# A change to a kernel

A Trainium2 kernel in Tile. Each change is traced through the code before it is run; then its result is given, and at the end why.

## The inputs

From the reference program:

~~~python
D_MODEL = 1024
BATCH = 1
SEQ = 2048
DEPTH = 1
DEC_BATCH = 8
DEC_SEQ = 1
PAST_LEN = 4096
PAGE_SIZE = 128
N_HEADS = 8
N_KV_HEADS = 2
HEAD_DIM = 64
ATTN_WIDTH = N_HEADS * HEAD_DIM
KV_WIDTH = N_KV_HEADS * HEAD_DIM
WINDOW = 128
BLOCK = 128
ROPE_THETA = 10000.0
ATTN_SCALE = HEAD_DIM ** -0.5
CONV_CH = D_MODEL - ATTN_WIDTH
CONV_K = 31
MIX_WIDTH = ATTN_WIDTH + CONV_CH
Q_END = ATTN_WIDTH
K_END = Q_END + KV_WIDTH
V_END = K_END + KV_WIDTH
IN_COLS = V_END + 2 * CONV_CH
D_FF = 2816
FFN_CONV_K = 3
PLE_DIM = 256
EPS = 1e-6
NEG_INF = -1e30
kernel_name = 'hymba_swa_sink_conformer_convffn_step'
_first_inputs = setup_inputs
_narrow_inputs = setup_inputs
~~~

The reference program's inputs, by name, type and shape:

~~~text
x_prompt: float32 [1, 2048, 1024]
x_sample: float32 [8, 1, 1024]
state_attn_k: float32 [1, 8, 128, 2, 64]
state_attn_v: float32 [1, 8, 128, 2, 64]
state_conv: float32 [1, 8, 30, 512]
state_ffn_conv: float32 [1, 8, 2, 2816]
p_prompt: float32 [1, 1, 2048, 256]
p_sample: float32 [1, 8, 1, 256]
norm_mix_g: float32 [1, 1024]
w_in: float32 [1, 1024, 1792]
q_norm_g: float32 [1, 64]
k_norm_g: float32 [1, 64]
attn_sinks: float32 [1, 8]
conv_w: float32 [1, 31, 512]
conv_b: float32 [1, 512]
conv_ln_g: float32 [1, 512]
conv_ln_b: float32 [1, 512]
w_out: float32 [1, 1024, 1024]
norm_ffn_g: float32 [1, 1024]
w_ffn_in: float32 [1, 1024, 5632]
ffn_conv_w: float32 [1, 3, 2816]
ffn_conv_b: float32 [1, 2816]
w_ffn_out: float32 [1, 2816, 1024]
norm_ple_g: float32 [1, 1024]
w_ple_gate: float32 [1, 1024, 1024]
w_ple_proj: float32 [1, 256, 1024]
~~~

## The kernel

This version passes the check below. Parts that the changes do not touch are left out, as marked.

~~~python
from contextlib import ExitStack
import concourse.bass as bass
import concourse.tile as tile
from concourse import mybir
from concourse._compat import with_exitstack
F32 = mybir.dt.float32
F32R = mybir.dt.float32r
BF16 = mybir.dt.bfloat16
AF = mybir.ActivationFunctionType
ALU = mybir.AluOpType
AX = mybir.AxisListType
PS = bass.MemoryType.PSUM
DR = bass.MemoryType.DRAM
DM = 1024
KD = 8
SEQ = 2048
NDEC = 8
HALF = 1024
QT = 512
# ... lines 20 to 23 left out
DFF = 2816
NF = DFF // 128
# ... lines 26 to 28 left out
def hybrid_layer_kernel(ctx: ExitStack, tc: tile.TileContext, I, O):
    nc = tc.nc
    DV, AC, GP, PE, SY = nc.vector, nc.scalar, nc.gpsimd, nc.tensor, nc.sync
# ... lines 32 to 39 left out
    def pool(name, bufs=1, side="left", space=None, reuse="tile"):
        kw = {"space": space} if space is not None else {"side": side}
# ... lines 42 to 44 left out
    const, _ = ctx.enter_context(tc.tile_pool(name="const", bufs=1, side="left")), None
    dram = ctx.enter_context(tc.tile_pool(name="dram", bufs=1, space=DR))
    mixd = [dram.tile([DM, HALF], F32, name="mixA"), dram.tile([DM, HALF + NDEC], F32, name="mixB")]
    glud = [dram.tile([CC, 30 + QT + (NDEC if q == 3 else 0)], F32, name=f"glud{q}") for q in range(4)]
    hd = [[dram.tile([128, HALF + NDEC], F32, name=f"h{i}_{m}") for m in range(KD)] for i in range(2)]
    actd = [dram.tile([128, HALF + NDEC], F32, name=f"actd{f}") for f in range(NF)]
    decd = dram.tile([NDEC, QKV], F32, name="decd")
    agd = [dram.tile([128, 2, 1024], F32, name=f"agd{i}") for i in range(8)]
    mixo = [dram.tile([2, CC, HALF], F32, name=f"mixo{i}") for i in range(2)]
# ... lines 54 to 56 left out
    def cload(name, shape, src):
        t = const.tile(shape, F32, name=name)
        SY.dma_start(t, src)
        return t
    w_pool, _ = ctx.enter_context(tc.tile_pool(name="wst", bufs=2, side="left")), None
    w4 = {}
    class W:
# ... lines 64 to 69 left out
        def add(src, keep=None, first=True):
            W.seq.append(("raw", src, keep) if first else ("hl", keep, None))
        @staticmethod
        def add_pair(g, u):
            W.seq.append(("raw", g, None))
            W.seq.append(("sum", u, None))
            W.seq.append(("a22", None, None))
        @staticmethod
        def load_to(n):
            while W.nload < min(n, len(W.seq)):
                kind, src, _ = W.seq[W.nload]
                if kind in ("raw", "sum"):
                    r = w_pool.tile([128, 1024], F32, tag="raw", bufs=2, name="raw")
                    dst = r.rearrange("p (k n) -> p k n", k=src.shape[1]) if len(src.shape) == 3 else r
                    SY.dma_start(dst, src)
# ... lines 85 to 90 left out
        def topup(ahead=3):
            late, W.stores = W.stores, []
            W.load_to(W.nuse + 2)
            while W.nsplit < min(W.nuse + ahead, len(W.seq)):
                i = W.nsplit
                kind, src, dst = W.seq[i]
                W.load_to(i + 1)
                if kind == "hl":
                    hl = W.whl()
                    SY.dma_start(hl.bitcast(F32), src)
                elif kind == "raw":
                    hl = W.whl()
                    r = W.raws.pop(i)
                    hilo(hl[:, 0], hl[:, 1], r)
                    if dst is not None:
                        W.stores.append((dst, hl))
                    if i + 1 < len(W.seq) and W.seq[i + 1][0] == "sum":
                        W.g = r
                elif kind == "sum":
                    g, u = W.g, W.raws.pop(i)
                    W.g, W.u = None, u
                    a11, a12, a21, a22 = g[:, :512], g[:, 512:], u[:, :512], u[:, 512:]
                    t = w4["pool"].tile([128, 512], F32, tag="s1f", bufs=1, name="s1f")
                    DV.tensor_tensor(t, a21, a22, op=ALU.add)
                    DV.tensor_tensor(a21, a11, a21, op=ALU.subtract)
                    DV.tensor_tensor(a11, t, a11, op=ALU.subtract)
                    DV.tensor_tensor(a12, a12, a11, op=ALU.subtract)
                    s24, s31 = W.whl(), W.whl()
                    hilo(s24[:, 0], s24[:, 1], g)
                    hilo(s31[:, 0, 512:], s31[:, 1, 512:], t)
                    hilo(s31[:, 0, :512], s31[:, 1, :512], a21)
                    hl = (s24, s31)
                else:
                    hl = w4["pool"].tile([128, 2, 512], F32R, tag="w4", bufs=1, name="w4")
                    hilo(hl[:, 0], hl[:, 1], W.u[:, 512:])
                    W.u = None
                W.hls[i] = hl
                W.nsplit += 1
                W.load_to(W.nsplit + 2)
            for dst, hl in late:
                SY.dma_start(dst, hl.bitcast(F32))
        @staticmethod
        def get(k=0):
            assert W.nuse + k in W.hls
            return W.hls[W.nuse + k]
        @staticmethod
        def done(n=1):
            for _ in range(n):
                W.hls.pop(W.nuse)
                W.nuse += 1
    def col(src, c0):
        return src[:, :, c0:c0 + 128]
# ... lines 143 to 146 left out
    for _ in range(2):
        for m in range(KD):
            W.add(col(w_out, m * 128))
    OUTP = [[(0, 512), (512, 512)], [(0, 384), (384, 384), (768, 264)]]
    for half in range(2):
        if half:
            for _ in range(2):
                for m in range(KD):
                    W.add(col(w_out, m * 128))
        for f in range(NF):
            W.add_pair(col(w_ffi, f * 128), col(w_ffi, DFF + f * 128))
        for _ in OUTP[half]:
            for mg in range(2):
                for f in range(0, NF, 2):
                    W.add(w_ffo[f * 128:(f + 2) * 128, mg * 512:(mg + 1) * 512].rearrange("(a p) n -> p a n", p=128))
    for _ in range(4):
        for m in range(KD):
            W.add(col(w_gate, m * 128))
    def mm3(ps, wh, wl, xh, xl, first, last, more=False):
        PE.matmul(ps, wh, xh, start=first, stop=False, skip_group_check=more)
        PE.matmul(ps, wh, xl, start=False, stop=False, skip_group_check=more)
        PE.matmul(ps, wl, xh, start=False, stop=last, skip_group_check=more)
    def mm_tile(ps, hl, R, o, n):
        for k in range(KD):
            mm3(ps, hl[:, 0, k * 128:(k + 1) * 128], hl[:, 1, k * 128:(k + 1) * 128],
                R[k][:, 0, o:o + n], R[k][:, 1, o:o + n], k == 0, k == KD - 1)
    def mm_prod(ps, hl, c0, R, o, n, first):
        for k in range(4):
            w = slice(c0 + k * 128, c0 + (k + 1) * 128)
            mm3(ps, hl[:, 0, w], hl[:, 1, w], R[k][:, 0, o:o + n], R[k][:, 1, o:o + n],
                first and k == 0, k == 3, more=not first)
# ... lines 178 to 183 stand in the diff
    ident = const.tile([128, 128], F32, name="ident")
    neghalf = const.tile([128, 16], F32, name="neghalf")
    GP.memset(neghalf, -0.5)
    ones = const.tile([128, 1], F32, name="ones")
    GP.memset(ones, 1.0)
    oinv = const.tile([128, 128], F32, name="oinv")
    GP.memset(oinv, 1.0 / CC)
    gains = const.tile([128, 3, KD], F32, name="gains")
    cvec = const.tile([128, 4, CK + 3], F32, name="cvec")
    t_p = ctx.enter_context(tc.tile_pool(name="tmp", bufs=2, side="left"))
    conv_p = ctx.enter_context(tc.tile_pool(name="conv", bufs=2, side="right"))
    at_p, at_st = pool("attn")
    for tg, n, bf in (("qn", 640, 1), ("t1", 640, 1), ("sq", 640, 1), ("kd", 256, 1), ("tab", 256, 1), ("vf", 128, 1),
                      ("sig", 520, 1), ("qT", 1024, 1), ("P", 1040, 2)):
        at_p.tile([128, n], F32R if tg == "qT" else F32, tag=tg, bufs=bf, name=f"first_{tg}")
# ... lines 199 to 207 left out
    def load_x(q):
        ts = []
        for t in range(4):
            xt = x_pool.tile([128, DM], F32, tag="x", name="x")
            SY.dma_start(xt, x_p[q * QT + t * 128:q * QT + (t + 1) * 128, :])
            ts.append(xt)
        xq[q] = ts
    def norm_x(q):
        ts = xq[q]
        ss = at_p.tile([128, 4], F32, tag="xs", name="xss")
# ... lines 218 to 236 left out
    def norm_xd():
# ... lines 238 to 241 left out
        ss = at_p.tile([64, 1], F32, tag="xs", name="xdss")
        jk = at_p.tile([64, 128], F32, tag="sq", bufs=1, name="xdj")
        AC.activation(jk, xd, func=AF.Square, accum_out=ss)
# ... lines 245 to 249 left out
        AC.activation(xd, xd, func=AF.Identity, scale=rs)
        T = ttile("xdT")
        PE.transpose(T[:, :64], xd, ident[:64, :64])
        AC.copy(xdT, T[:, :64])
    R1 = {}
    def xn_k(q, k):
        rt = r1_p.tile([128, 2, QT + NDEC], F32R, tag="r1", name="r1")
        g = gains[:, 0, k:k + 1]
# ... lines 258 to 260 left out
        AC.activation(rt[:, 0, :QT], T, func=AF.Identity, scale=g)
        DV.scalar_tensor_tensor(rt[:, 1, :QT], T, g, rt[:, 0, :QT].bitcast(F32), op0=ALU.mult, op1=ALU.subtract)
        if q == 3:
            xk = xdT.rearrange("p (b k) -> p b k", k=KD)[:, :, k]
            AC.activation(rt[:, 0, QT:], xk, func=AF.Identity, scale=g)
            DV.scalar_tensor_tensor(rt[:, 1, QT:], xk, g, rt[:, 0, QT:].bitcast(F32), op0=ALU.mult, op1=ALU.subtract)
        R1[q, k] = rt
# ... lines 268 to 280 left out
    AC.copy(gains.rearrange("p a k -> p (a k)"), T[:, :24])
    W.topup(1)
    for k in range(KD):
        xn_k(0, k)
    W.topup()
# ... lines 286 to 288 left out
    AC.copy(cvec.rearrange("p a k -> p (a k)"), T[:, :136])
# ... lines 290 to 302 left out
    def load_wq(n):
        for k in range(len(wq_raw), min(len(wq_raw) + n, KD)):
# ... lines 305 to 308 left out
    def split_wq():
        k = len(wq)
        if k < KD:
            r = wq_raw[k]
            t = wq_p.tile([128, 2, QKV], F32R, name=f"wq{k}")
            AC.copy(t[:, 0], r[:, :QKV])
            GP.tensor_tensor(t[:, 1], r[:, :QKV], t[:, 0].bitcast(F32), op=ALU.subtract)
            wq.append(t)
# ... lines 317 to 321 left out
    def conv_piece(conv_p, q):
        half, off = divmod(q * QT, HALF)
        co = []
        gi = {}
        def get(c):
            t = conv_p.tile([128, 30 + QT], F32, tag="gi", bufs=2, name="gi")
            if q == 0:
                GP.memset(t[:, 0:30], 0.0)
                SY.dma_start(t[:, 30:], glud[q][c * 128:(c + 1) * 128, 30:30 + QT])
            else:
                SY.dma_start(t, glud[q][c * 128:(c + 1) * 128, 0:30 + QT])
            gi[c] = t
        for c in range(4):
            while (q, c) not in glu_done:
                yield -1
            get(c)
            t = gi.pop(c)
            co.append(conv_p.tile([128, 520], F32, tag="co", bufs=5, name="co")[:, :QT])
            DV.tensor_scalar(co[c], t[:, 0:QT], cvec[:, c, 0:1], cvec[:, c, CK:CK + 1], op0=ALU.mult, op1=ALU.add)
            yield 350
            for i in range(1, CK):
                DV.scalar_tensor_tensor(co[c], t[:, i:i + QT], cvec[:, c, i:i + 1], co[c], op0=ALU.mult, op1=ALU.add)
                yield 610
        yield from layer_norm(conv_p, co, QT, 4, mixd[half], off)
    def layer_norm(conv_p, co, n, ntt, dst, off):
        s = t_p.tile([128, QT], F32, tag="s", bufs=2, name="lns")[:, :n]
        DV.tensor_tensor(s, co[0], co[1], op=ALU.add)
        DV.tensor_tensor(s, s, co[2], op=ALU.add)
        DV.tensor_tensor(s, s, co[3], op=ALU.add)
# ... lines 351 to 354 left out
        AC.copy(mean, T[:, :n])
        yield None
        sq = t_p.tile([128, QT], F32, tag="s", bufs=2, name="lnsq")[:, :n]
        for c in range(4):
            DV.tensor_tensor(co[c], co[c], mean, op=ALU.subtract)
# ... lines 360 to 362 left out
        AC.activation(sq, co[0], func=AF.Square)
        for c in range(1, 4):
            AC.activation(sq2, co[c], func=AF.Square)
            DV.tensor_tensor(sq, sq, sq2, op=ALU.add)
            yield None
        rs = conv_p.tile([128, 4], F32, tag="lnr", name="lnr")
# ... lines 369 to 379 left out
        rb = t_p.tile([128, QT], F32, tag="s", bufs=2, name="lnrb")[:, :n]
# ... lines 381 to 390 left out
    def conv_dec(conv_p, p):
        hist = p.tile([128, 2, CC], F32, tag="st", name="chist")
        src = I["state_conv"][0].rearrange("b t c -> (b t) c").rearrange("(r p) c -> p r c", p=120)
        SY.dma_start(hist[:120], src)
        cur = conv_p.tile([128, 4, 38], F32, tag="cur", bufs=1, name="cur")
        SY.dma_start(cur, glud[3].rearrange("(c p) t -> p c t", p=128)[:, :, 30 + QT - 30:])
        cod = conv_p.tile([128, 4, NDEC], F32, tag="co", bufs=5, name="cod")
        co = [cod[:, c] for c in range(4)]
        yield None
        for c in range(4):
            T = ttile("chT")
            for r in range(2):
                PE.transpose(T[:, r * 120:(r + 1) * 120], hist[:120, r, c * 128:(c + 1) * 128], ident[:120, :120])
            tm = t_p.tile([128, NDEC, 30], F32, tag="s", bufs=2, name="chm")
            DV.tensor_tensor(tm, T[:, :240].rearrange("p (b t) -> p b t", b=NDEC),
                             cvec[:, c, 0:30].unsqueeze(1).to_broadcast([128, NDEC, 30]), op=ALU.mult)
            DV.tensor_reduce(co[c], tm, axis=AX.X, op=ALU.add)
            DV.scalar_tensor_tensor(co[c], cur[:, c, 30:], cvec[:, c, 30:31], co[c], op0=ALU.mult, op1=ALU.add)
            DV.tensor_scalar_add(co[c], co[c], cvec[:, c, CK:CK + 1])
            yield None
        yield from layer_norm(conv_p, co, NDEC, 1, mixd[1], HALF)
        T = ttile("ncT")
        for c in range(4):
            PE.transpose(T[:38, c * 128:(c + 1) * 128], cur[:, c], ident)
        ncv = t_p.tile([38, CC], F32, tag="s", bufs=2, name="ncv")
        AC.copy(ncv, T[:38])
        SY.dma_start(O["new_conv_prompt"][0, 0], ncv[:30])
        SY.dma_start(O["new_conv_sample"][0, :, 29, :], ncv[30:38])
        yield None
    bg_list = []
    step_ns = [0]
    def bg(ns):
        p0 = tc.cur_priority
        while bg_list and ns > 0:
            try:
                c = next(bg_list[0])
            except StopIteration:
                bg_list.pop(0)
                continue
            if c == -1:
                break
            ns -= step_ns[0] if c is None else c
        tc.cur_priority = p0
    vts = {-1: v0}
    def qk_stage(b, pq, pkv):
# ... lines 436 to 446 left out
        for i in range(2):
            GP.tensor_tensor(tab[:r, i].rearrange("p a e d -> p (a e) d"),
                             cs[:r, i].unsqueeze(1).to_broadcast([r, 4, 32]),
                             gtab[:r, i].rearrange("p a e d -> p (a e) d"), op=ALU.mult)
        if b < 16:
            vt = at_p.tile([128, 2, 2, HD], F32R, tag="v", bufs=5, name="v")
            hilo(vt[:, :, 0], vt[:, :, 1], pkv[:, 128:256].rearrange("p (g d) -> p g d", g=2))
            vts[b] = vt
        if b >= 15:
            vf = at_p.tile([128, 128], F32, tag="vf", bufs=1, name="vf")
            AC.copy(vf[:r], pkv[:r, 128:256])
# ... lines 458 to 464 left out
        t1 = at_p.tile([128, 640], F32, tag="t1", bufs=1, name="t1")
# ... lines 466 to 470 left out
        if b == 16:
            DV.tensor_tensor(hv(qn[:r, :512], 8), hv(pq[:r], 8), rs[:r, 0:8].unsqueeze(2).to_broadcast([r, 8, HD]), op=ALU.mult)
            qsrc = qn
        DV.tensor_tensor(hv(qn[:r, 512:], 2), hv(pkv[:r, :128], 2), rs[:r, 8:10].unsqueeze(2).to_broadcast([r, 2, HD]), op=ALU.mult)
        for i, (a, e, h) in enumerate(((0, 512, 8), (512, 640, 2))):
            C = tab[:r, 0, i].rearrange("p e d -> p (e d)").unsqueeze(1).to_broadcast([r, h, HD])
            Sn = tab[:r, 1, i].unsqueeze(1).to_broadcast([r, h, 2, 32])
            src = (qsrc if i == 0 else qn)[:r, a:e]
            DV.tensor_tensor(hv(t1[:r, a:e], h), hv(src, h), C, op=ALU.mult)
            DV.tensor_tensor(sq[:r, a:e].rearrange("p (h e d) -> p h e d", h=h, e=2), sw(src, h), Sn, op=ALU.mult)
            if i == 0:
                GP.tensor_tensor(qn[:r, a:e], t1[:r, a:e], sq[:r, a:e], op=ALU.add)
            else:
                DV.tensor_tensor(kd[:r], hv(t1[:r, a:e], 2).unsqueeze(2).to_broadcast([r, 2, 2, HD]),
# ... lines 485 to 492 left out
    def attn_block(b, pq, pkv):
# ... lines 494 to 501 left out
        T2 = ttile("kTp")
        for g in range(2):
            PE.transpose(T2[:, g * 128:(g + 1) * 128], kd[:, g].rearrange("p a d -> p (a d)"), ident)
        hilo(qT[:, 0].rearrange("p j t -> p (j t)"), qT[:, 1].rearrange("p j t -> p (j t)"), T)
        s = b % 2 + 1
        k2 = T2[:, :256].rearrange("p (g t) -> p g t", g=2)
        hilo(kTr[:, 0, :, s, :], kTr[:, 1, :, s, :], k2)
# ... lines 509 to 513 left out
        def scores(g):
            P = at_p.tile([128, 4, 260], F32, tag="P", bufs=2, name="P")
            GP.tensor_copy(P[:, :, 256:257], sinkb[:, 4 * g:4 * g + 4].unsqueeze(2))
            Ps[g] = P
            S = [psS.tile([128, 2, 256], F32, tag="S", name="S") for _ in range(2)]
# ... lines 519 to 543 left out
        def p_tr(g):
            for c in cks:
# ... lines 546 to 549 left out
                hilo(PT[:, 0], PT[:, 1], T)
                PTs[g, c] = PT
        def pv(g):
# ... lines 553 to 562 left out
            AC.copy(ost.rearrange("p h t -> p (h t)"), Op)
            half, t0 = divmod(b * 128, HALF)
# ... lines 565 to 585 left out
    GROUPS = [[(0, 512)], [(0, 256), (256, 264)]]
    RW = 520
# ... lines 588 to 591 left out
    def st_tile(name):
        return P2["st"].tile([128, STW], F32, tag="st", name=name)
    def acc_tile(name):
        return acc_p.tile([128, HALF + NDEC], F32, tag="acc", bufs=1, name=name)
    def s2_tile(name):
        return t2_p.tile([128, RW], F32, tag="s2", bufs=3, name=name)
    def tt_of(o, n):
        out = []
        while n > 0:
            out.append((o // 128, o, min(128, n)))
# ... lines 602 to 605 left out
    def new_R(nm, where, dt=F32R):
        return [RP[w].tile([128, 2, RW], dt, tag=f"R{w}", bufs=(16, 12)[w - 1], name=nm) for w in where]
    def fill_mix(R, half, o, n, ks=range(KD), stage=None):
        stage = stage or s2_tile
        lo = o % 512
        for k in ks:
            s = stage("mst")
            rows = slice(k * 128, (k + 1) * 128)
            if k < 4:
                s2 = stage("mst2")
                npr = min(n, HALF - o)
                SY.dma_start(s[:, :npr], mixo[half][0, rows, o:o + npr])
                SY.dma_start(s2[:, :npr], mixo[half][1, rows, o:o + npr])
                if npr < n:
                    SY.dma_start(s[:, npr:n], mixd[half][rows, o + npr:o + n])
                (GP if half else DV).tensor_tensor(s[:, :npr], s[:, :npr], s2[:, :npr], op=ALU.add)
            else:
                SY.dma_start(s[:, :n], mixd[half][rows, o:o + n])
            hilo(R[k][:, 0, lo:lo + n], R[k][:, 1, lo:lo + n], s[:, :n])
    def stats(acc, rt, o, n, t0=None):
        T = ttile("st")
        tts = tt_of(o, n)
        for tt, to, r in tts:
            PE.matmul(T[:r, tt:tt + 1], acc[:, to:to + r], ones[:, 0:1], start=True, stop=True)
        for tt, to, r in tts:
            if r < 128:
                DV.tensor_copy(rt[:r, tt:tt + 1], T[:r, tt:tt + 1])
                rstd(rt[:r, tt:tt + 1], rt[:r, tt:tt + 1], rt[:r, tt:tt + 1], 1, DM)
        full = [tt for tt, to, r in tts if r == 128]
        a, e = full[0], full[-1] + 1
        DV.tensor_copy(rt[:, a:e], T[:, a:e])
        rstd(rt[:, a:e], rt[:, a:e], rt[:, a:e], e - a, DM)
    def bcast(rt, rb, o, n):
        T = ttile("rb")
        for tt, to, r in tt_of(o, n):
            PE.transpose(T[:, to - o:to - o + r], rt[:r, tt:tt + 1].to_broadcast([r, 128]), ident[:r, :r])
        AC.copy(rb[:, o:o + n], T[:, :n])
    def h_stage(half, k, o, n):
# ... lines 644 to 653 stand in the diff
        lo, hi = pieces[0][0], pieces[-1][0] + pieces[-1][1]
        t0 = half * HALF
        nt = (min(hi, HALF) - lo) // 128
        xr = xpool() if xpool else P2["st"].tile([128, STW], F32, tag="st", name="xr")
        xr = xr[:, :nt * 128].rearrange("p (a c) -> p a c", c=128)
        SY.dma_start(xr, x_p[t0 + lo:t0 + lo + nt * 128, m * 128:(m + 1) * 128].rearrange("(a p) c -> p a c", p=128))
        xsrc = [xr[:, a] for a in range(nt)]
        if xs is not None:
            xsrc.append(xs[:NDEC, m * 128:(m + 1) * 128])
        ho = P2["st"].tile([128, STW], F32, tag="st", name="hst")
        for o, n in pieces:
            ps = mtile("wo")
            mm_tile(ps[:, :n], hl, R, o - lo, n)
            T = ttile("xres")
            for tt, to, r in tt_of(o, n):
                src = xsrc[(to - lo) // 128]
                PE.transpose(T[:, to - o:to - o + r], src, ident[:r, :r])
            v = ho[:, o - lo:o - lo + n]
            AC.copy(v, T[:, :n])
            DV.tensor_tensor(v, v, ps[:, :n], op=ALU.add)
            add_sq(acc, v, m, o, n)
        SY.dma_start(hd[half][m][:, lo:hi], ho[:, :hi - lo])
        W.done()
        W.topup()
    def add_sq(acc, src, m, o, n):
        if m == 0:
            AC.activation(acc[:, o:o + n], src, func=AF.Square)
        else:
            sq = t_p.tile([128, QT], F32, tag="s", bufs=2, name="sqh")
            AC.activation(sq[:, :n], src, func=AF.Square)
            DV.tensor_tensor(acc[:, o:o + n], acc[:, o:o + n], sq[:, :n], op=ALU.add)
    def qkv_unit(q, t):
        b = q * 4 + t
        r = 128 if t < 4 else NDEC
        pq = psM.tile([128, 512], F32, tag="mm", name="pq")
        pk = psM.tile([128, 512], F32, tag="mm", name="pk")
        for k in range(KD):
            rt = R1[q, k]
            xh, xl = rt[:, 0, t * 128:t * 128 + r], rt[:, 1, t * 128:t * 128 + r]
            f, l = k == 0, k == KD - 1
# ... lines 694 to 701 left out
    def ag_unit(q, i):
        c, isa = divmod(i, 2)
        pieces = [(0, 512)] if q < 3 else [(0, 256), (256, 264)]
        N = QT + (NDEC if q == 3 else 0)
        hl = W.get()
        pss = []
        for o, n in pieces:
            ps = psM.tile([128, 512], F32, tag="mm", name="ag")
            for k in range(KD):
                mm3(ps[:, :n], hl[:, 0, k * 128:(k + 1) * 128], hl[:, 1, k * 128:(k + 1) * 128],
                    R1[q, k][:, 0, o:o + n], R1[q, k][:, 1, o:o + n], k == 0, k == KD - 1)
            pss.append(ps)
        W.done()
        if not isa:
            sig = at_p.tile([128, QT + NDEC], F32, tag="sig", bufs=1, name="sig")
            for (o, n), ps in zip(pieces, pss):
                AC.activation(sig[:, o:o + n], ps[:, :n], func=AF.Sigmoid)
            sigs[c] = sig
        else:
            sig = sigs.pop(c)
            gl = sig
            for (o, n), ps in zip(pieces, pss):
                DV.tensor_tensor(gl[:, o:o + n], ps[:, :n], sig[:, o:o + n], op=ALU.mult)
# ... lines 725 to 728 left out
        W.topup()
# ... lines 730 to 739 left out
    for q in range(4):
        ia = iq = 0
        L = len(orders[q])
        for si, ch in enumerate(orders[q]):
# ... lines 744 to 747 left out
            if ch == "a":
                ag_unit(q, ia)
                ia += 1
                if ia == 2 and q < 2:
                    bg_list.append(conv_piece(conv_p, q))
            else:
# ... lines 754 to 757 left out
                live.append(ent)
            run_live()
            bg(2500)
# ... lines 761 to 769 left out
            else:
                if si == L - 6:
                    x_st.close()
                    wq_st.close()
                    R_p = ctx.enter_context(tc.tile_pool(name="R", bufs=1, side="right", reuse_waits="tile"))
# ... lines 775 to 777 left out
                    def early_stage(name):
                        turn[0] += 1
                        return at_p.tile([128, 640], F32, tag=("t1", "sq", "qn")[turn[0] % 3], bufs=1, name=name)[:, :QT]
                if si >= L - 6 and 2 * (si - L + 6) < KD:
                    fill_mix(Rm0, 0, 0, 512, ks=range(2 * (si - L + 6), 2 * (si - L + 6) + 2), stage=early_stage)
            slot += 1
        if q < 3:
            for k in range(2, KD):
                xn_k(q + 1, k)
    r1_st.close()
    acc_p = ctx.enter_context(tc.tile_pool(name="acc", bufs=1, side="right", reuse_waits="tile"))
    acc = acc_tile("accA")
# ... lines 790 to 792 left out
    while live:
        w_out_unit(0, Rm0, mo, C0, acc)
        mo += 1
        run_live()
        bg(2500)
# ... lines 798 to 803 left out
    st_p = ctx.enter_context(tc.tile_pool(name="st", bufs=5, side="left", reuse_waits="tile"))
    const2 = ctx.enter_context(tc.tile_pool(name="const2", bufs=1, side="left", reuse_waits="tile"))
    fvec = const2.tile([128, NF, 20], F32, name="fvec")
    fhist = const2.tile([128, NF, 2], F32, name="fhist")
    fnew = const2.tile([128, NF, 10], F32, name="fnew")
    rts = [const2.tile([128, 9], F32, name=f"rt{i}") for i in range(4)]
    ps6 = ctx.enter_context(tc.tile_pool(name="ps6", bufs=6, space=PS, reuse_waits="tile"))
    P2["st"], P2["mm"] = st_p, ps6
    w4["pool"] = ctx.enter_context(tc.tile_pool(name="w4", bufs=1, side="left"))
    dec_p, dec_st = pool("dec")
    def decode_steps():
        for a in range(0, NF, 11):
# ... lines 816 to 824 left out
            AC.copy(fvec[:, a:a + 11].rearrange("p f j -> p (f j)"), T[:, :220])
# ... lines 826 to 831 left out
    def decode_attn():
        K = st_p.tile([128, NDEC, 128], F32, tag="st", name="dK")
        SY.dma_start(K, I["state_attn_k"][0].rearrange("b j g d -> j b (g d)"))
        q = dec_p.tile([NDEC, QKV], F32, name="dq")
# ... lines 836 to 838 left out
        kT = dec_p.tile([128, HALF + NDEC], F32, name="dkT")
        qTz = dec_p.tile([128, 64], F32, name="dqT")
        DV.memset(qTz, 0.0)
        qg = dec_p.tile([NDEC, 4, 2, HD], F32, name="dqg")
        DV.tensor_scalar_mul(qg, q[:, :512].rearrange("b (g h d) -> b h g d", g=2, h=4), -1.0)
        yield
        for a in range(2):
# ... lines 846 to 848 left out
            AC.copy(kT[:, a * 512:(a + 1) * 512], T)
        T = ttile("dqTp")
        for hh in range(4):
            PE.transpose(T[:, hh * 8:(hh + 1) * 8], qg[:, hh].rearrange("b g d -> b (g d)"), ident[:NDEC, :NDEC])
        PE.transpose(T[:, 32:40], q[:, 512:640], ident[:NDEC, :NDEC])
        for g in range(2):
            DV.tensor_copy(qTz[g * 64:(g + 1) * 64, g * 32:(g + 1) * 32], T[g * 64:(g + 1) * 64, :32])
        DV.tensor_copy(kT[:, HALF:], T[:, 32:40])
        dm = st_p.tile([128, HALF + NDEC], F32, tag="st", name="dmask")
        SY.dma_start(dm[:64], I["c_dmask"])
        P = dec_p.tile([64, HALF + NDEC], F32, name="dP")
# ... lines 860 to 870 left out
        AC.activation(P, P, func=AF.Exp, bias=mx[:, 3:4], accum_out=mx[:, 4:5])
# ... lines 872 to 875 left out
        Vc = st_p.tile([128, NDEC, 128], F32, tag="st", name="dV")
# ... lines 877 to 882 left out
        AC.copy(PT[:, :8].rearrange("p b r -> p (b r)"), T)
        T = ttile("dPTn")
        PE.transpose(T[:NDEC, :64], P[:, HALF:], ident[:64, :64])
        AC.copy(PT[:NDEC, 8], T[:NDEC, :64])
# ... lines 887 to 890 left out
        PE.matmul(T[:, :64], q[:, 640:768], PT[:NDEC, 8, :], start=False, stop=True)
        oc = dec_p.tile([128, 4, NDEC], F32, name="dOc")
        for g in range(2):
            AC.copy(oc[g * 64:(g + 1) * 64].rearrange("p h b -> p (h b)"), T[g * 64:(g + 1) * 64, g * 32:(g + 1) * 32])
            SY.dma_start(mixd[1][g * 256:(g + 1) * 256, HALF:].rearrange("(h d) b -> d h b", d=HD), oc[g * 64:(g + 1) * 64])
# ... lines 896 to 900 left out
    def dec_step():
        try:
            next(dec_gen)
        except StopIteration:
            pass
    def spread(m, first, n=KD):
        c = KD - first
        return range(n * (m - first) // c, n * (m - first + 1) // c) if m >= first else []
    step_ns[0] = 1300
    Rm1 = new_R("mixA1", [1] * 8)
    for m in range(mo, KD):
        w_out_unit(0, Rm0, m, C0, acc)
        if m == 4:
            while bg_list:
                bg(1e9)
        elif m < 4:
            bg(4000)
        fill_mix(Rm1, 0, 512, 512, ks=spread(m, mo))
        if m > 4:
# ... lines 920 to 925 stand in the diff
            if m == 0:
                stats(acc, rt, 0, 512)
# ... lines 928 to 947 stand in the diff
            SY.dma_start(b22[k], hd[half][k + 4][:, 512:512 + n])
            SY.dma_start(b12[k], hd[half][k][:, 512:512 + n])
# ... lines 950 to 958 stand in the diff
            return t[:, p, :n].bitcast(F32)
# ... lines 960 to 973 stand in the diff
            split(T3[k], b12[k])
        B22 = new_R("B22", wb)
        for k in range(4):
            split(B22[k], b22[k])
        T4 = new_R("T4", w4_)
        for k in range(4):
# ... lines 980 to 990 stand in the diff
            GP.tensor_copy(ext[:, 0:2], fhist[:, f, :])
        fv = fvec[:, f]
        w0, w1, w2, bi = (fv[:, i:i + 1] for i in (16, 17, 18, 19))
        def gate(o, n):
            t = s2_tile("ft")
            AC.activation(t[:, :n], ext[:, 2 + o:2 + o + n], func=AF.Identity, scale=w2, bias=bi)
            npr = min(n, HALF - o)
            DV.scalar_tensor_tensor(t[:, :npr], ext[:, 1 + o:1 + o + npr], w1, t[:, :npr], op0=ALU.mult, op1=ALU.add)
            DV.scalar_tensor_tensor(t[:, :npr], ext[:, o:o + npr], w0, t[:, :npr], op0=ALU.mult, op1=ALU.add)
            if npr < n:
                sv = fv[:, 0:16].rearrange("p (b s) -> p b s", s=2)
                DV.scalar_tensor_tensor(t[:, npr:n], sv[:, :, 1], w1, t[:, npr:n], op0=ALU.mult, op1=ALU.add)
                DV.scalar_tensor_tensor(t[:, npr:n], sv[:, :, 0], w0, t[:, npr:n], op0=ALU.mult, op1=ALU.add)
            AC.activation(t[:, :n], t[:, :n], func=AF.Gelu)
# ... lines 1005 to 1025 stand in the diff
            DV.tensor_tensor(ext[:, 514 + o:514 + o + n], Z[:, :n], s2, op=ALU.add)
            mm_prod(X[:, :n], h22, 0, T4, o, n, False)
            if o == last:
                W.topup(6)
            t = gate(o, n0)
# ... lines 1031 to 1045 stand in the diff
        def prep(n):
            while len(acts) < min(n, NF * len(pcs)):
# ... lines 1048 to 1056 stand in the diff
            for mg in range(2):
                ps = [mtile("fo") for _ in range(4)]
                for f in range(0, NF, 2):
                    hl = W.get()
                    for j in range(2):
                        a = acts[p * NF + f + j]
                        for i in range(4):
                            w = slice(j * 512 + i * 128, j * 512 + (i + 1) * 128)
                            mm3(ps[i][:, :n], hl[:, 0, w], hl[:, 1, w], a[:, 0, :n], a[:, 1, :n],
                                f + j == 0, f + j == NF - 1)
# ... lines 1067 to 1073 stand in the diff
                    m = 4 * mg + i
                    t = h_stage(half, m, o, n)
                    DV.tensor_tensor(t, t, ps[i][:, :n], op=ALU.add)
                    SY.dma_start(hd[half][m][:, o:o + n], t)
# ... lines 1078 to 1088 stand in the diff
        nst[0] += 1
        if nst[0] % 8 < 3:
            return s2_tile(name)
        return conv_p.tile([128, QT], F32, tag="co", bufs=5, name=name)
    Rmix = {}
    def mid_fill(p, mg, i):
        if (p, mg) != (1, 1):
            return
        if i == 0:
            while bg_list:
                bg(1e9)
            Rmix[0] = new_R("mixB0", [1] * 8)
        if i < KD:
            fill_mix(Rmix[0], 1, 0, 512, ks=[i], stage=mid_stage)
    ffn_out(0, acc2, [1] * 8 + [2] * 8 + [1] * 6 + [1] * 2 + [2] * 4 + [1] * 8 + [2] * 8, mid_fill,
            lambda p: stats(acc2, rts[1], *OUTP[0][p]))
    def co_tile():
        return conv_p.tile([128, QT], F32, tag="co", bufs=5, name="xrB")
    accB = acc_tile("accB")
    Rm1 = new_R("mixB1", [2] * 4 + [1] * 4)
    for o, n in C1[1]:
        fill_mix(Rm1, 1, o, n, stage=mid_stage)
    for m in range(KD):
        w_out_unit(1, Rmix[0], m, C0, accB, None, co_tile)
# ... lines 1113 to 1122 stand in the diff
        for o, n in (C1[half] if j else C0):
            for k in ks:
                hn_k(Rp[half, j], half, k, 2, rb, o, n)
    def ple_fill(p, mg, i):
        if (p, mg, i) == (2, 0, 0):
            rbs[0] = st_tile("rbA2")
            for o in (0, 512):
                bcast(rts[1], rbs[0], o, 512)
        if (p, mg) != (2, 1):
            return
        if i == 0:
            Rp[0, 0] = new_R("pA0", [2] * 2 + [1] * 4 + [2] * 2)
        if i < KD:
            ple_R(0, 0, [i], rbs[0])
    rbs = {}
    ffn_out(1, acc3, [1] * 4 + [2] * 8 + [1] * 4 + [2] * 4 + [1] * 2 + [1] * 6 + [1] * 4 + [2] * 8 + [1] * 4
# ... lines 1139 to 1141 left out
    def load_wp():
# ... lines 1143 to 1146 left out
        m = i % KD
        r = conv_p.tile([128, 2, 128], F32, tag="co", bufs=5, name="wpr")
        SY.dma_start(r, w_proj[:, m * 128:(m + 1) * 128].rearrange("(k p) c -> p k c", p=128))
        t = conv_p.tile([128, 2, 2, 128], F32R, tag="gi", bufs=2, name="wps")
        hilo(t[:, 0], t[:, 1], r)
# ... lines 1152 to 1155 left out
    def make_p(half, pcs, where):
        pt = new_R("pt", where)
        base = pcs[0][0]
        for o, n in pcs:
            pn = st_p.tile([128, STW], F32, tag="st", name="pn")[:, :1024].rearrange("p (a c) -> p a c", c=256)
            tts = tt_of(o, n)
            nt = sum(r == 128 for _, _, r in tts)
            SY.dma_start(pn[:, :nt], p_p[half * HALF + o:half * HALF + o + nt * 128, :].rearrange("(a p) c -> p a c", p=128))
            if nt < len(tts):
                SY.dma_start(pn[:NDEC, nt], p_s)
            for kp in range(2):
                T = ttile("pT")
                for i, (tt, to, r) in enumerate(tts):
                    PE.transpose(T[:, to - o:to - o + r], pn[:r, i, kp * 128:(kp + 1) * 128], ident[:r, :r])
                a = o - base
                hilo(pt[kp][:, 0, a:a + n], pt[kp][:, 1, a:a + n], T[:, :n])
# ... lines 1172 to 1175 left out
    def flush_y(keep):
        while len(pend) > keep:
# ... lines 1178 to 1180 left out
            for i, (tt, to, r) in enumerate(tts):
                PE.transpose(T[:r, i * 128:(i + 1) * 128], y[:, to - o:to - o + r], ident)
            ys = st_p.tile([128, STW], F32, tag="st", name="ys")[:, :512].rearrange("p (a c) -> p a c", c=128)
            nt = sum(r == 128 for _, _, r in tts)
            AC.copy(ys[:, :nt].rearrange("p a c -> p (a c)"), T[:, :nt * 128])
            t0 = half * HALF + o
            SY.dma_start(y_p[t0:t0 + nt * 128, m * 128:(m + 1) * 128].rearrange("(a p) c -> p a c", p=128), ys[:, :nt])
            if nt < len(tts):
                AC.copy(ys[:NDEC, nt], T[:NDEC, nt * 128:(nt + 1) * 128])
                SY.dma_start(y_s[:, m * 128:(m + 1) * 128], ys[:NDEC, nt])
    ple_n = [0]
    def ple_unit(half, R, m, pieces, pt):
        hl = W.get()
# ... lines 1194 to 1196 left out
        base = pieces[0][0]
        for o, n in pieces:
            a = o - base
            pg = mtile("pg")
            mm_tile(pg[:, :n], hl, R, a, n)
            pp = mtile("pp")
            for kp in range(2):
                mm3(pp[:, :n], wp[:, 0, kp], wp[:, 1, kp],
                    pt[kp][:, 0, a:a + n], pt[kp][:, 1, a:a + n], kp == 0, kp == 1)
            sg = s2_tile("sg")
            AC.activation(sg[:, :n], pg[:, :n], func=AF.Sigmoid)
            y = conv_p.tile([128, QT], F32, tag="co", bufs=5, name="y")
            DV.tensor_tensor(y[:, :n], sg[:, :n], pp[:, :n], op=ALU.mult)
            DV.tensor_tensor(y[:, :n], y[:, :n], h_stage(half, m, o, n), op=ALU.add)
            pend.append((half, m, o, n, y))
            flush_y(1)
        W.done()
        W.topup()
    pt0 = make_p(0, C0, [1] * 2)
    Rp[0, 1] = new_R("pA1", [2] * 2 + [1] * 6)
# ... lines 1217 to 1223 stand in the diff
    rbs[1] = st_tile("rb3")
    for o, n in C0 + C1[1]:
        bcast(rts[3], rbs[1], o, n)
    Rp[1, 0] = new_R("pB0", [1] * 4 + [2] * 4)
    for m in range(KD):
        ple_unit(0, Rp[0, 1], m, C1[0], pt1)
        ple_R(0, 1, [m], rbs[1])
        if m == 4:
            pb0 = make_p(1, C0, [1] * 2)
    Rp[1, 1] = new_R("pB1", [2] * 4 + [1] * 4)
    for m in range(KD):
        ple_unit(1, Rp[1, 0], m, C0, pb0)
        ple_R(1, 1, [m], rbs[1])
        if m == 4:
            pb1 = make_p(1, C1[1], [2] * 2)
    for a in range(0, NF, 4):
        nf = min(4, NF - a)
        T = ttile("nfT")
        for i in range(nf):
            PE.transpose(T[:10, i * 128:(i + 1) * 128], fnew[:, a + i, :], ident)
        s = t2_p.tile([10, RW], F32, tag="s2", bufs=3, name="nfs")
        AC.copy(s[:, :nf * 128], T[:10, :nf * 128])
        SY.dma_start(O["new_ffn_conv_prompt"][0, 0, :, a * 128:(a + nf) * 128], s[0:2, :nf * 128])
        SY.dma_start(O["new_ffn_conv_sample"][0, :, 1, a * 128:(a + nf) * 128], s[2:10, :nf * 128])
    for m in range(KD):
# ... lines 1249 to 1275 left out
def kernel(**inputs):
# ... lines 1277 to 1292 left out
    return tuple(r.results[0][f"out_{n}"] for n, _ in _OUTS)
~~~

## The check

Each version is built for the chip and then run in the instruction-level simulator with its race detector on. The run must end, and the outputs must be finite and agree with the reference within bounds. A version can fail by a data race, a semaphore race, a deadlock, NaN or inf, wrong values, a read of memory that it has not written, or a refusal by the build. The simulator fills memory that was never written with NaN and refuses most reads of bytes that still belong to an earlier tile. Tile gives a tile its slot at its first write; tiles of one tag take their slots in the order in which the code first writes them, while other ready work may be reordered; a deadlock over slots is found when the kernel is built.

## Change 1, to the kernel above

~~~diff
--- before.py
+++ after.py
@@ -178,6 +178,9 @@
     def hilo(hi, lo, src):
         AC.copy(hi, src)
         DV.tensor_tensor(lo, src, hi.bitcast(F32), op=ALU.subtract)
+    def hl_inplace(t, n):
+        v = t[:, 1, :n].bitcast(F32)
+        hilo(t[:, 0, :n], t[:, 1, :n], v)
     def rstd(dst, ss, tmp, cols, n):
         GP.tensor_scalar(tmp, ss, 1.0 / n, EPS, op0=ALU.mult, op1=ALU.add)
         GP.tensor_tensor(dst, tmp, neghalf[:dst.shape[0], :cols], op=ALU.pow)
@@ -644,10 +647,11 @@
         t = s2_tile("hs")
         SY.dma_start(t[:, :n], hd[half][k][:, o:o + n])
         return t[:, :n]
-    def hn_k(R, half, k, gi, rb, o, n):
-        t = h_stage(half, k, o, n)
+    def hn_k(R, half, k, gi, rb, o, n, keep=None):
+        src = h_stage(half, k, o, n)
+        t = src if keep is None else keep
         lo = o % 512
-        DV.scalar_tensor_tensor(t, t, gains[:, gi, k:k + 1], rb[:, o:o + n], op0=ALU.mult, op1=ALU.mult)
+        DV.scalar_tensor_tensor(t, src, gains[:, gi, k:k + 1], rb[:, o:o + n], op0=ALU.mult, op1=ALU.mult)
         hilo(R[k][:, 0, lo:lo + n], R[k][:, 1, lo:lo + n], t)
     def w_out_unit(half, R, m, pieces, acc, xs=None, xpool=None):
         hl = W.get()
@@ -920,6 +924,10 @@
             dec_step()
     def w_out_second(half, R, acc, rt, Rb, step, xs=None, xpool=None):
         rb = st_tile("rb")
+        b11 = []
+        if half:
+            for k in range(KD):
+                GP.memset(Rb[k][:, :, 512:512 + NDEC].bitcast(F32), 0.0)
         for m in range(KD):
             w_out_unit(half, R, m, C1[half], acc, xs, xpool)
             step()
@@ -928,20 +936,24 @@
             if m == 1:
                 bcast(rt, rb, 0, 512)
             for k in spread(m, 2):
-                hn_k(Rb, half, k, 1, rb, 0, 512)
-        return rb
+                if k < 4:
+                    b11.append(conv_p.tile([128, RW], F32, tag="co", bufs=5, name="b11"))
+                    if half:
+                        GP.memset(b11[k][:, 512:], 0.0)
+                hn_k(Rb, half, k, 1, rb, 0, 512, b11[k][:, :512] if k < 4 else None)
+        return rb, b11
     Rb = new_R("bA", [1] * 8)
-    rb = w_out_second(0, Rm1, acc, rts[0], Rb, dec_step)
+    rb, b11 = w_out_second(0, Rm1, acc, rts[0], Rb, dec_step)
     for _ in range(20):
         dec_step()
     dec_st.close()
     RP[2] = ctx.enter_context(tc.tile_pool(name="R2", bufs=1, side="right", reuse_waits="tile"))
-    def build_T(half, Rb, rb, acc, rt, w2, w1, wt, w3, wb, w4_):
+    def build_T(half, Rb, rb, b11, acc, rt, w2, w1, wt, w3, wb, w4_):
         n = 512 + (NDEC if half else 0)
         T2, T1 = new_R("T2", w2), new_R("T1", w1)
         tmp = [t.bitcast(F32) for t in new_R("tB", wt, F32)]
         b22, b12 = [t[:, 0, :n] for t in tmp], [t[:, 1, :n] for t in tmp]
-        t1 = [conv_p.tile([128, RW], F32, tag="co", bufs=5, name="t1f")[:, :n] for _ in range(4)]
+        t1 = [t[:, :n] for t in b11]
         t2 = [conv_p.tile([128, RW], F32, tag="gi", bufs=2, name="t2f")[:, :n] for _ in range(2)]
         t2 += [conv_p.tile([128, RW], F32, tag="co", bufs=5, name="t2f")[:, :n], s2_tile("t2f")[:, :n]]
         for k in range(4):
@@ -950,9 +962,6 @@
         stats(acc, rt, 512, n)
         for o, c in C1[half]:
             bcast(rt, rb, o, c)
-        if half:
-            for k in range(KD):
-                GP.memset(Rb[k][:, :, 512:n].bitcast(F32), 0.0)
         bc = rb[:, 512:512 + n]
         tt = DV.tensor_tensor
         def f32(t, p):
@@ -960,14 +969,13 @@
         def split(t, src):
             hilo(t[:, 0, :n], t[:, 1, :n], src)
         for k in range(4):
+            DV.scalar_tensor_tensor(b12[k], b12[k], gains[:, 1, k:k + 1], bc, op0=ALU.mult, op1=ALU.mult)
+            tt(t1[k], b12[k], t1[k], op=ALU.subtract)
+            split(T1[k], t1[k])
+        for k in range(4):
             DV.scalar_tensor_tensor(b22[k], b22[k], gains[:, 1, k + 4:k + 5], bc, op0=ALU.mult, op1=ALU.mult)
-            DV.scalar_tensor_tensor(b12[k], b12[k], gains[:, 1, k:k + 1], bc, op0=ALU.mult, op1=ALU.mult)
-            tt(t1[k], b12[k], f32(Rb[k], 0), op=ALU.subtract)
-            tt(t1[k], t1[k], f32(Rb[k], 1), op=ALU.subtract)
             tt(t2[k], b22[k], t1[k], op=ALU.subtract)
             split(T2[k], t2[k])
-        for k in range(4):
-            split(T1[k], t1[k])
         T3 = new_R("T3", w3)
         for k in range(4):
             tt(b12[k], b22[k], b12[k], op=ALU.subtract)
@@ -980,11 +988,14 @@
             tt(t2[k], f32(Rb[k + 4], 0), t2[k], op=ALU.subtract)
             tt(t2[k], t2[k], f32(Rb[k + 4], 1), op=ALU.add)
             split(T4[k], t2[k])
-        return Rb[:4], Rb[4:], T2, T1, T3, B22, T4
-    def ffn_in(half, RT, f):
-        B11, B21, T2, T1, T3, B22, T4 = RT
-        hg, (hs, ht), h22 = W.get(0), W.get(1), W.get(2)
-        ext, sa, sb = st_tile("ext"), st_tile("snA"), st_tile("snB")
+        return T2, T1, T3, B22, T4
+    class FfnIn:
+        pass
+    def ffn_in(half, Rb, f, base=0):
+        B11, B21 = Rb[:4], Rb[4:]
+        hg = W.get(base)
+        ext, sa = st_tile("ext"), st_tile("snA")
+        sbs = []
         if half == 0:
             GP.memset(ext[:, 0:2], 0.0)
         else:
@@ -1005,21 +1016,29 @@
             return t
         tot = sum(n for _, n in GROUPS[half])
         last = GROUPS[half][-1][0]
-        for o, n in GROUPS[half]:
+        def first(o, n):
             n0 = min(n, 512 - o)
-            s1, s2 = sa[:, o:o + n], sa[:, RW + o:RW + o + n]
-            s5, s3 = sb[:, o:o + n], sb[:, RW + o:RW + o + n]
+            s1 = sa[:, o:o + n]
             X = mtile("X")
             mm_prod(X[:, :n], hg, 0, B11, o, n, True)
             AC.copy(s1, X[:, :n])
             Y = mtile("Y")
             mm_prod(Y[:, :n], hg, 512, B21, o, n, True)
             DV.tensor_tensor(ext[:, 2 + o:2 + o + n0], Y[:, :n0], s1[:, :n0], op=ALU.add)
-            mm_prod(X[:, :n], hs, 0, T2, o, n, False)
-            AC.copy(s2, X[:, :n])
+            return X
+        def second(o, n, X, RT):
+            T2, T1, T3, B22, T4 = RT
+            (hs, ht), h22 = W.get(1), W.get(2)
+            if not sbs:
+                sbs.append(st_tile("snB"))
+            sb = sbs[0]
+            n0 = min(n, 512 - o)
+            s2, s5, s3 = sa[:, RW + o:RW + o + n], sb[:, o:o + n], sb[:, RW + o:RW + o + n]
             Z = mtile("Z")
             mm_prod(Z[:, :n], ht, 512, T1, o, n, True)
             AC.copy(s5, Z[:, :n])
+            mm_prod(X[:, :n], hs, 0, T2, o, n, False)
+            AC.copy(s2, X[:, :n])
             mm_prod(X[:, :n], ht, 0, T3, o, n, False)
             AC.copy(s3, X[:, :n])
             mm_prod(Z[:, :n], hs, 512, B22, o, n, False)
@@ -1031,15 +1050,39 @@
             DV.tensor_tensor(t[:, :n0], t[:, :n0], X[:, :n0], op=ALU.mult)
             SY.dma_start(actd[f][:, o:o + n0], t[:, :n0])
             GP.tensor_tensor(s3, s3, s5, op=ALU.add)
-        t = gate(512, tot)
-        DV.tensor_tensor(t[:, :tot], t[:, :tot], sb[:, RW:RW + tot], op=ALU.mult)
-        SY.dma_start(actd[f][:, 512:512 + tot], t[:, :tot])
-        if half == 0:
-            GP.tensor_copy(fhist[:, f, :], ext[:, HALF:HALF + 2])
-        else:
-            GP.tensor_copy(fnew[:, f, :], ext[:, HALF:HALF + 10])
-        W.done(3)
-        bg(5500)
+        def finish(ns):
+            sb = sbs[0]
+            t = gate(512, tot)
+            DV.tensor_tensor(t[:, :tot], t[:, :tot], sb[:, RW:RW + tot], op=ALU.mult)
+            SY.dma_start(actd[f][:, 512:512 + tot], t[:, :tot])
+            if half == 0:
+                GP.tensor_copy(fhist[:, f, :], ext[:, HALF:HALF + 2])
+            else:
+                GP.tensor_copy(fnew[:, f, :], ext[:, HALF:HALF + 10])
+            W.done(3)
+            bg(ns)
+        u = FfnIn()
+        u.first, u.second, u.finish = first, second, finish
+        return u
+    def ffn_in_all(half, Rb, build, ns, start=None):
+        gs = GROUPS[half]
+        u0 = ffn_in(half, Rb, 0)
+        x0 = [u0.first(*g) for g in gs]
+        W.topup(4)
+        u1 = ffn_in(half, Rb, 1, 3)
+        x1 = [u1.first(*g) for g in gs]
+        RT = build()
+        if start:
+            start()
+        for u, xs in ((u0, x0), (u1, x1)):
+            for g, X in zip(gs, xs):
+                u.second(*g, X, RT)
+            u.finish(ns)
+        for f in range(2, NF):
+            u = ffn_in(half, Rb, f)
+            for g in gs:
+                u.second(*g, u.first(*g), RT)
+            u.finish(ns)
     def ffn_out(half, acc, where, step=None, done=None):
         pcs = OUTP[half]
         acts = []
@@ -1048,9 +1091,8 @@
                 p, f = divmod(len(acts), NF)
                 o, c = pcs[p]
                 a, = new_R("act", [where[len(acts)]])
-                t = s2_tile("as")
-                SY.dma_start(t[:, :c], actd[f][:, o:o + c])
-                hilo(a[:, 0, :c], a[:, 1, :c], t[:, :c])
+                SY.dma_start(a[:, 1, :c].bitcast(F32), actd[f][:, o:o + c])
+                hl_inplace(a, c)
                 acts.append(a)
         prep(6)
         for p, (o, n) in enumerate(pcs):
@@ -1067,7 +1109,7 @@
                     W.done()
                     W.topup()
                     prep((p + 1) * NF + f + 2 if mg else p * NF + min(NF, f + 8))
-                    bg(3000)
+                    bg(3700)
                     if step:
                         step(p, mg, f // 2)
                 for i in range(4):
@@ -1078,11 +1120,11 @@
                     add_sq(acc, t, m, o, n)
             if done:
                 done(p)
-    RT = build_T(0, Rb, rb, acc, rts[0], [2] * 4, [2] * 4, [2] * 4, [1] * 4, [1] * 4, [2] * 4)
-    step_ns[0] = 2500
-    bg_list += [conv_piece(conv_p, 2), conv_piece(conv_p, 3), conv_dec(conv_p, st_p)]
-    for f in range(NF):
-        ffn_in(0, RT, f)
+    def start_conv():
+        step_ns[0] = 2500
+        bg_list.extend([conv_piece(conv_p, 2), conv_piece(conv_p, 3), conv_dec(conv_p, st_p)])
+    ffn_in_all(0, Rb, lambda: build_T(0, Rb, rb, b11, acc, rts[0], [2] * 4, [2] * 4, [2] * 4, [1] * 4, [1] * 4, [2] * 4),
+               4300, start_conv)
     acc2 = acc_tile("acc2")
     nst = [0]
     def mid_stage(name):
@@ -1113,10 +1155,8 @@
     xs = st_tile("xs")
     SY.dma_start(xs[:NDEC, :DM], x_s)
     Rb = new_R("bB", [1] * 4 + [2] * 4)
-    rb = w_out_second(1, Rm1, accB, rts[2], Rb, lambda: None, xs, co_tile)
-    RT = build_T(1, Rb, rb, accB, rts[2], [2] * 4, [1] * 4, [1] * 4, [2] * 4, [1] * 4, [1] * 4)
-    for f in range(NF):
-        ffn_in(1, RT, f)
+    rb, b11 = w_out_second(1, Rm1, accB, rts[2], Rb, lambda: None, xs)
+    ffn_in_all(1, Rb, lambda: build_T(1, Rb, rb, b11, accB, rts[2], [2] * 4, [1] * 4, [1] * 4, [2] * 4, [1] * 4, [1] * 4), 0)
     acc3 = acc_tile("acc3")
     Rp = {}
     def ple_R(j, half, ks, rb):
@@ -1217,7 +1257,7 @@
     for m in range(KD):
         ple_unit(0, Rp[0, 0], m, C0, pt0)
         ple_R(1, 0, [m], rbs[0])
-        if m == 0:
+        if m == 3:
             stats(acc3, rts[3], 0, HALF + NDEC)
         if m == 4:
             pt1 = make_p(0, C1[0], [2] * 2)
~~~

### Trace

1. The diff, hunk by hunk.
- `hl_inplace` is added: it splits the fp32 value in plane 1 of an R tile into both planes.
- `hn_k` gains `keep`, a destination for the scaled fp32 value.
- `w_out_second` gets earlier zeroing of `Rb` columns 512:520, four `b11` tiles (tag "co", 5 slots) and a second return value.
- `build_T` takes `b11` as `t1`, loses its memset, and orders the T1 work before T2.
- `ffn_in` becomes `first`, `second` and `finish`, with `snB` taken lazily and the Z product moved before X's second product.
- `ffn_in_all` runs `first` for units 0 and 1 before `build`, with `W.topup(4)`.
- `ffn_out` loads act tiles by DMA straight into plane 1; bg budgets change.
- Half 1 drops `co_tile` in `w_out_second`, so `xr` comes from tag "st".
- `stats(acc3, ...)` moves from m == 0 to m == 3.

2. `hl_inplace`: are its overlapping operands ordered? The DMA writes `a[:, 1, :c].bitcast(F32)`; `AC.copy(hi, src)` reads it; `DV.tensor_tensor(lo, src, hi...)` reads and overwrites the same addresses. The subtract needs `hi`, so it follows the copy that read `src`. The overlap is exact, element on element. The Trainium skill's VectorE page warns of partial overlap in the two-port modes, and says `tensor_tensor` has no such mode; fp32 runs at 1×. Width c is at most 512 in a 520-column tile. The values equal the old ones. Closed.

3. Does the act DMA create a slot cycle? The tile list, the tags and the first-write order are those of the old `hilo`; only the first writer becomes the DMA. Piece 0 of half 0 takes 14 R1 and 8 R2 slots. At mg = 1, f = 0, `prep(24)` adds 2 R1, making 16 of 16. The next four are R2, 12 of 12. The following R1 act is index 28, requested when f + 2 = 7 or more, after the first acts' last matmuls have been emitted. Every needed release precedes its request in the code. The s2 staging pressure falls.

4. `b11` by hand. `spread(m, 2)` gives m=2: k 0; m=3: 1; m=4: 2,3; m=5: 4; m=6: 5; m=7: 6,7. So appends occur for k = 0..3 in order and `b11[k]` exists when indexed. `hn_k` writes `t` = `b11[k][:, :512]` from the staged `src`, then splits it. Half 0 later reads 512 columns. Half 1 reads 520, and `GP.memset(b11[k][:, 512:], 0.0)` writes the last eight. No column stays unwritten.

5. Do the "co" slots suffice? Four `b11` plus one `t2f` make 5 of 5. Conv pieces 2 and 3 are appended by `start_conv`, after `RT = build()`. In half 1 the old `co_tile` for `xr` would have competed; the call now passes no `xpool`. Whether the decode lines left out use "co" is not printed. The printed loop drains `bg_list` at m == 4 provided `mo` is at most 4; the old `build_T` wanted all five slots soon after the same point, so demand does not grow beyond five.

6. "st" has 5 slots. In half 1 during `w_out_second`: `xs`, `rb`, `xr`, `hst`, so 4. `xr` needs nt·128 = 512 columns. Then in `ffn_in_all`: `rb`, `ext0`, `snA0`, `ext1`, `snA1` make 5 of 5, with `xs` last read at m = 7. Is a sixth asked for too early? `snB` is created only inside `second`, after `build()` has emitted the last read of `bc` from `rb`. Had `snB` stayed at the top of `ffn_in`, its slot would still be taken only at its first write, inside `second`. `build_T` itself takes no st tile. After unit 0 finishes, its three free up for unit 1 and f = 2. `conv_dec`'s `chist` comes after two pieces whose taps alone take about 74600 ns each, against 22·4300 = 94600 for all of half 0's units, so it misses the tight point.

7. PSUM: `ps6` has 6 slots; the body of `mtile` is not printed. Half 1 has two groups, so the order is X0a, Y0a, X0b, Y0b, X1a, Y1a, X1b, Y1b. Four X are held and Ys free on the DVE add into `ext`; at worst 6 are in use at Y1b without waiting. In `second`, four X plus one Z make 5. Each X keeps its own bank across `build`, and the PSUM page says two groups open at once in the same bank × quadrant cannot both use `first_mm`; `build_T`'s transposes go through `ttile`. The has_written bits of X therefore survive to `mm_prod(X..., False)`.

8. Is the sum order changed? X gets B11, then T2 (copied to s2), then T3 (s3), then T4. Z gets T1 (s5), then B22. Moving Z's first product ahead alters no bank's sequence. `s1` is read only in `first`. `gate(256, 256)` reads `ext` down to column 256, written by group a's `first`. Values hold.

9. Weight indices. On entry, the last `topup()` has split nuse..nuse+2: raw g0, sum, a22. `topup(4)` splits nuse+3, raw g1, which `W.get(3)` reads. g0 is used only in `first`, already emitted, so live hl tiles stay at s24, s31 and g1, three. Raw: g1 kept in `W.g`, u1 already loaded by the last `topup()`; two slots, with u0 freed by a22. Then unit 0's `topup(6)` splits indices 4 and 5 after hs, ht and h22 are last used, so tag w4 with one slot is free. `done(3)` makes unit 1's `W.get(1)`, `W.get(2)` point at 4 and 5. A middle unit, f = 2, sees the old pattern, and so does f = 21.

10. `Rb` zeroing in half 1 is now before `first`, which reads columns 256:520. `hn_k` fills 0:512 and the memset 512:520, both planes. R1 at that time: mixB0 8, mixB1 4, bB 4 = 16; R2: 4 + 4 = 8. They fit.

11. `build_T` order. tB is first written by DMA, then T1, T2, T3, B22, T4. Half 0 R2: 4 + 4 + 4 = 12, and T4 reuses tB after `split(B22[k], b22[k])` and T3. Half 1 R1: bB 4, tB 4, T1 4, B22 4 = 16, T4 after tB; R2: bB, T2, T3 = 12. Algebra: t1 = b12 − b11, T2 = b22 − t1, as before. b12 is scaled before use and b22 in the next loop.

12. `stats` at m == 3: `acc3` is complete and is the last acc tile; `rts[3]` is first read by `bcast(rts[3], rbs[1], ...)` after the loop. `bg_list.extend` avoids a local rebinding inside `start_conv`.

13. Weighing: no fault was found. The riskiest new access is the sixth st request, `snB`, with five slots held across `build()`; its first write, `AC.copy(s5, Z[:, :n])` in `second`, reached only after `RT = build()`, closes it. Residual doubt lies in unprinted slot counts. The forecast is a pass.

Verdict before the run: it passes the check (chance of passing: 88 in 100).

### Result

The version passed the check. It also gave the right result on a Trainium2 chip.

## Why change 1 passed

A near version read memory that it had not written, or went out of bounds:

~~~text
RuntimeError: Attempt to read data for sbuf tensor bB_12190 (id: 1289) accessed memory that's potentially conflicting with
  - wq5_425 (line 316, id: 68)
~~~

From that version to this one:

~~~diff
--- before.py
+++ after.py
@@ -926,4 +926,7 @@
         rb = st_tile("rb")
         b11 = []
+        if half:
+            for k in range(KD):
+                GP.memset(Rb[k][:, :, 512:512 + NDEC].bitcast(F32), 0.0)
         for m in range(KD):
             w_out_unit(half, R, m, C1[half], acc, xs, xpool)
@@ -960,7 +963,4 @@
         for o, c in C1[half]:
             bcast(rt, rb, o, c)
-        if half:
-            for k in range(KD):
-                GP.memset(Rb[k][:, :, 512:n].bitcast(F32), 0.0)
         bc = rb[:, 512:512 + n]
         tt = DV.tensor_tensor
~~~

`ffn_in_all` runs `u0.first` and `u1.first` before `RT = build()`. In half 1 the second group is `(256, 264)`, so `mm_prod(X[:, :n], hg, 0, B11, o, n, True)` and its `B21` twin read columns 256 to 519 of all eight `Rb` tiles, in both planes. `hn_k` fills only 0 to 511.

The last eight columns come from `GP.memset(Rb[k][:, :, 512:512 + NDEC].bitcast(F32), 0.0)`. It now stands in `w_out_second`, before the unit loop and so before any `first`.

The near version kept the memset in `build_T`, behind four `first` calls. There the eight columns were read before any write of them as `bB`, since `hn_k` had written only columns 0 to 511, and the bytes still belonged to an earlier tile. The message says so: a read of `bB_12190` met `wq5_425`. The reader is likely a `first` matmul on the second group; the message names no instruction.

In the older kernel the same memset inside `build_T` was safe, because every `ffn_in` call followed `build_T`. The rule comes from the simulator's message and the stated check, and the order from the code.

The trace in hindsight. The forecast was right. Step 10 decided it: "`Rb` zeroing in half 1 is now before `first`, which reads columns 256:520", and 256 + 264 = 520 confirms it. Step 13 ranked the `snB` slot as the riskiest access; the near run shows a failure at the columns step 10 closed.

Recounted: 16 of 16 R1 and 12 of 12 R2 in step 11, 74600 ns for the taps of a piece and 94600 ns in step 6, and the `spread` values in step 4.

Steps 5, 7 and 9 rested partly on left-out lines: the decode lines, `mtile` and `W.whl`. The pass settles those doubts for the simulator, and the chip's right result agrees.

To carry over. When a change moves a tile's readers ahead of a builder function, list the column ranges those readers touch and check that every writer, including a small padding memset inside that builder, moved ahead too.
